# A change to a kernel

A Trainium2 kernel in Tile for eight cores. Each change is traced through the code before it is run; then its result is given, and at the end why.

## The inputs

From the reference program:

~~~python
D_MODEL = 1024
BATCH = 1
SEQ = 512
DEPTH = 1
D_MIX = D_MODEL
D_ATTN = D_MIX // 2
D_LRU = D_MIX - D_ATTN
HEAD_DIM = 64
N_ATTN_HEADS = D_ATTN // HEAD_DIM
N_LRU_BLOCKS = 8
LRU_BLOCK = D_LRU // N_LRU_BLOCKS
CONV_WIDTH = 4
RG_C = 8.0
MOBA_BLOCK = 256
MOBA_TOPK = 3
Q_CHUNK = 32
D_IN = 4 * D_ATTN + 2 * D_LRU
EPS = 1e-6
kernel_name = "hybrid_moba_rglru_adaln"
_drawn_inputs = setup_float32
def setup_float32(seed: int = 0) -> dict:
    key = jax.random.key(0)
    ks = jax.random.split(key, 20)
    f32 = jnp.float32
    L = DEPTH
    nrm = lambda k, shape, s: jax.random.normal(k, shape, f32) * s
    u = jax.random.uniform(ks[13], (L, D_LRU), f32, 0.9, 0.999)
    a0 = u ** (1.0 / RG_C)
    return {
        "x": jax.random.normal(ks[0], (BATCH, SEQ, D_MODEL), f32),
        "c": jax.random.normal(ks[1], (BATCH, D_MODEL), f32),
        "norm_w": 1.0 + nrm(ks[2], (L, D_MODEL), 0.05),
        "ada_w": nrm(ks[3], (L, D_MODEL, 3 * D_MODEL), D_MODEL ** -0.5),
        "ada_b": nrm(ks[4], (L, 3 * D_MODEL), 0.01),
        "w_in": nrm(ks[5], (L, D_MODEL, D_IN), D_MODEL ** -0.5),
        "conv_w": nrm(ks[6], (L, CONV_WIDTH, D_LRU), CONV_WIDTH ** -0.5),
        "conv_b": nrm(ks[7], (L, D_LRU), 0.01),
        "rg_a_w": nrm(ks[8], (L, N_LRU_BLOCKS, LRU_BLOCK, LRU_BLOCK), LRU_BLOCK ** -0.5),
        "rg_a_b": nrm(ks[9], (L, D_LRU), 0.01),
        "rg_x_w": nrm(ks[10], (L, N_LRU_BLOCKS, LRU_BLOCK, LRU_BLOCK), LRU_BLOCK ** -0.5),
        "rg_x_b": nrm(ks[11], (L, D_LRU), 0.01),
        "rg_lambda": jnp.log(a0) - jnp.log1p(-a0),
        "attn_out_norm_w": 1.0 + nrm(ks[14], (L, D_ATTN), 0.05),
        "lru_out_norm_w": 1.0 + nrm(ks[15], (L, D_LRU), 0.05),
        "w_out": nrm(ks[16], (L, D_MIX, D_MODEL), D_MIX ** -0.5),
        "final_norm_w": 1.0 + nrm(ks[17], (D_MODEL,), 0.05),
    }
def setup_float32(seed=0):
    import zlib
    import numpy as np
    out = dict(_drawn_inputs(seed))
    spreads = {}
    factors = {'ada_b': 4.631,
     'conv_b': 8.0,
     'rg_a_b': 59.939,
     'rg_x_b': 23.333,
     'attn_out_norm_w': 3.379,
     'lru_out_norm_w': 3.894}
    for name, (base, spread) in spreads.items():
        noise = np.random.default_rng([zlib.crc32(name.encode()), seed]).standard_normal(out[name].shape)
        drawn = base * np.exp(spread * noise) if base else spread * noise
        out[name] = __import__('jax').numpy.asarray(drawn.astype(out[name].dtype))
    for name, factor in factors.items():
        out[name] = (out[name] * factor).astype(out[name].dtype)
    return out
def setup_inputs():
    return {k: jnp.asarray(v).astype(jnp.bfloat16) for k, v in setup_float32(0).items()}
~~~

## The kernel

This version passes the check below. Lines that stand in the diff are not repeated here, as marked.

~~~python
# ... lines 1 to 5 stand in the diff
AF = mybir.ActivationFunctionType
BF = mybir.dt.bfloat16
F32 = mybir.dt.float32
AX = mybir.AxisListType
R8 = ("core_a", "core_b", "hbm")
# ... lines 11 to 16 stand in the diff
        "c": (None, R8),
        "ada_w": (None, R8, None),
        "conv_w": (None, None, R8),
        "conv_b": (None, R8),
        "rg_a_w": (None, R8, None, None),
        "rg_x_w": (None, R8, None, None),
        "rg_a_b": (None, R8),
        "rg_x_b": (None, R8),
        "rg_lambda": (None, R8),
# ... lines 26 to 40 stand in the diff
    aug = []
    for h in range(8):
        s = 2.0 ** -(h + 1)
# ... lines 44 to 115 stand in the diff
        xssb = st([128, 1], BF, "xssb")
        xssl = st([128, 1], BF, "xssl")
# ... lines 118 to 162 stand in the diff
        V.tensor_scalar_mul(lA[:], rg[:], cv[:, 41:42])
        gbp = ps.tile([128, 2], F32, name="gbp", tag="b5")
        for g in range(2):
            for h in range(2):
                T.matmul(gbp[64 * h:64 * h + 64, g:g + 1], lhsT=rg[0:64, 64 * g:64 * g + 64], rhs=cvb[0:64, :],
# ... lines 168 to 331 stand in the diff
        rz = st([128, 1], F32, "rz")
        S.activation(rz[:], zsp[:], AF.Ln, scale=1.0 / 1024, bias=eps[:])
        S.activation(rz[:], rz[:], AF.Exp, scale=-0.5)
        of = st([128, 512], BF, "of")
        V.tensor_scalar_mul(of[:, 0:256], op[:, 0:256], rz[:])
        S.activation(of[:, 256:512], op[:, 256:512], AF.Copy, scale=rz[:])
        og = st([128, 8, 512], BF, "og")
        with tc.collective(replica_groups=G, shared_outs=[og[:]], sems=1) as cc:
            i1 = cc.remote_dma_broadcast_einops(og[:], of[:], remote_sem=cc.sems[0], repeat="R p f -> S p R f")
            cc.wait_inc(cc.sems[0], i1, acquire=[og[:]])
        ov = out[0].rearrange("(r t) (h f) -> h t r f", r=8, h=2)
        for h in range(2):
            nc.sync.dma_start(out=ov[h], in_=og[64 * h:64 * h + 64, :, :])
~~~

## The check

Each version is built for the chip and then run in the instruction-level simulator with its race detector on. The run must end, and the outputs must be finite and agree with the reference within bounds. A version can fail by a data race, a semaphore race, a deadlock, NaN or inf, wrong values, a read of memory that it has not written, or a refusal by the build. The simulator fills memory that was never written with NaN and refuses most reads of bytes that still belong to an earlier tile. Tile gives a tile its slot at its first write; tiles of one tag take their slots in the order in which the code first writes them, while other ready work may be reordered; a deadlock over slots is found when the kernel is built.

## Change 1, to the kernel above

~~~diff
--- before.py
+++ after.py
@@ -1,5 +1,6 @@
 import numpy as np
 import ml_dtypes
+from contextlib import ExitStack
 from concourse import mybir
 import concourse.bass as bass
 AL = mybir.AluOpType
@@ -11,6 +12,8 @@
 G = [list(range(8))]
 NEG = -1.0e30
 EPS = 1e-6
+LNEXP = "natural_log_exp_and_others"
+SIGT = "sigmoid_and_others"
 def input_shard_spec():
     return {
         "x": (None, R8, None),
@@ -26,15 +29,7 @@
         "attn_out_norm_w": (None, R8),
         "lru_out_norm_w": (None, R8),
     }
-def _tables():
-    bf = ml_dtypes.bfloat16
-    i = np.arange(128)
-    ident = np.eye(128, dtype=np.float32)
-    mq = np.where(i[:, None] >= i[None, :], 0.0, NEG)
-    mk = mq.T
-    bones = ((i[:, None] // 64) == (i[None, :] // 64)).astype(np.float32)
-    pair = ((i[:, None] // 2) == (i[None, :] // 2)).astype(np.float32)
-    consts = np.concatenate([ident, mq, mk, bones, pair], axis=1).astype(bf)
+def _alibi_rows():
     pos = np.arange(512)
     hi, lo = (pos // 256) * 256.0, pos % 256.0
     one = np.ones(512)
@@ -44,72 +39,83 @@
         q = np.stack([one, one, -s * hi, -s * lo])
         k = np.stack([s * hi, s * lo, one, one])
         aug.append(np.stack([q, k], axis=1))
-    return consts, np.stack(aug).astype(bf)
+    return np.stack(aug).astype(ml_dtypes.bfloat16)
 def kernel(tc, ins, outs):
     nc = tc.nc
     V, S, P, T = nc.vector, nc.scalar, nc.gpsimd, nc.tensor
     out = outs[0]
-    consts_np, aug_np = _tables()
-    consts_d = nc.inline_tensor(consts_np, name="ctab")
-    aug_d = nc.inline_tensor(aug_np, name="augtab")
-    from contextlib import ExitStack
+    aug_d = nc.inline_tensor(_alibi_rows(), name="augtab")
     with ExitStack() as es:
         sb = es.enter_context(tc.sbuf_pool(name="sb", bufs=1))
         ps = es.enter_context(tc.psum_pool(name="ps", bufs=1))
+        pid_s = nc.sync.partition_id()
+        pid_a = S.partition_id()
+        es.enter_context(tc.manual_schedule())
         def st(shape, dt, name):
             return sb.tile(shape, dt, name=name)
-        pid = S.partition_id()
         xs = st([128, 512], BF, "xs")
-        nc.sync.dma_start(out=xs[:], in_=ins["x"][0].rearrange("t (h f) -> (t h) f", h=2))
         aw = st([128, 3072], BF, "aw")
-        nc.sync.dma_start(out=aw[:, 0:2048], in_=ins["ada_w"][0][:, 0:2048])
-        cst = st([128, 640], BF, "cst")
-        P.dma_start(out=cst[:], in_=consts_d[:, :])
-        cc_ = st([128, 1], BF, "ccol")
-        S.dma_start(out=cc_[:], in_=ins["c"][0].rearrange("(p o) -> p o", o=1))
+        ccol = st([128, 1], BF, "ccol")
         wi = st([128, 6, 8, 64], BF, "wi")
-        wv = ins["w_in"][0].rearrange("(k p) (s h d) -> s h p k d", p=128, s=6, h=8)
-        for s_ in (4, 2, 0, 1, 3, 5):
-            S.dma_start(out=wi[:, s_], in_=wv[s_][bass.ds(pid, 1)][0])
-        nc.sync.dma_start(out=aw[:, 2048:3072], in_=ins["ada_w"][0][:, 2048:3072])
-        ident, mq, mk = cst[:, 0:128], cst[:, 128:256], cst[:, 256:384]
-        bones, pair = cst[:, 384:512], cst[:, 512:640]
         qT = st([68, 512], BF, "qT")
         kT = st([68, 512], BF, "kT")
-        S.dma_start(out=qT[64:68, :], in_=aug_d[bass.ds(pid, 1), :, 0, :][0])
-        S.dma_start(out=kT[64:68, :], in_=aug_d[bass.ds(pid, 1), :, 1, :][0])
         sv = st([64, 128], BF, "sv")
-        V.memset(sv[:], 0.0)
-        P.dma_start(out=sv[0:24, :], in_=ins["ada_b"][0].rearrange("(g p) -> g p", p=128))
-        P.dma_start(out=sv[24:32, :], in_=ins["norm_w"][0].rearrange("(g p) -> g p", p=128))
-        P.dma_start(out=sv[32:40, :], in_=ins["final_norm_w"].rearrange("(g p) -> g p", p=128))
-        P.dma_start(out=sv[40:42, :], in_=ins["conv_w"][0].rearrange("(a b) d -> a (b d)", a=2))
-        for i, n in enumerate(["conv_b", "rg_a_b", "rg_x_b", "rg_lambda"]):
-            nc.sync.dma_start(out=sv[42 + i:43 + i, :].rearrange("o (r d) -> o r d", r=2),
-                              in_=ins[n][0:1, :].unsqueeze(1).to_broadcast([1, 2, 64]))
-        nc.sync.dma_start(out=sv[46:47, 0:64], in_=ins["attn_out_norm_w"][0:1, :])
-        nc.sync.dma_start(out=sv[46:47, 64:128], in_=ins["lru_out_norm_w"][0:1, :])
         rg = st([128, 192], BF, "rg")
-        for h in range(2):
-            P.dma_start(out=rg[64 * h:64 * h + 64, 0:64], in_=ins["rg_a_w"][0, 0])
-            P.dma_start(out=rg[64 * h:64 * h + 64, 64:128], in_=ins["rg_x_w"][0, 0])
         wo = st([128, 8, 1024], BF, "wo")
-        for h in range(2):
-            for q in range(2):
+        ident = st([128, 128], BF, "ident")
+        mq = st([128, 128], BF, "mq")
+        mk = st([128, 128], BF, "mk")
+        bones = st([128, 128], BF, "bones")
+        pair = st([128, 128], BF, "pair")
+        onesb = st([128, 128], BF, "onesb")
+        wz = st([128, 512], BF, "wz")
+        wv = ins["w_in"][0].rearrange("(k p) (s h d) -> s h p k d", p=128, s=6, h=8)
+        def load_wi(s):
+            nc.sync.dma_start(out=wi[:, s], in_=wv[s][bass.ds(pid_s, 1)][0])
+        nc.sync.dma_start(out=xs[:], in_=ins["x"][0].rearrange("t (h f) -> (t h) f", h=2))
+        nc.sync.dma_start(out=aw[:, 0:1024], in_=ins["ada_w"][0][:, 0:1024])
+        nc.sync.dma_start(out=aw[:, 1024:2048], in_=ins["ada_w"][0][:, 1024:2048])
+        for s in (4, 0, 1, 5, 3, 2):
+            load_wi(s)
+        nc.sync.dma_start(out=aw[:, 2048:3072], in_=ins["ada_w"][0][:, 2048:3072])
+        for q in range(2):
+            for h in range(2):
                 nc.sync.dma_start(
                     out=wo[64 * h:64 * h + 64, 4 * q:4 * q + 4, :],
                     in_=ins["w_out"][0][512 * h + 256 * q:512 * h + 256 * q + 256, :].rearrange("(r d) c -> d r c", d=64))
-        t1 = st([128, 1], F32, "t1")
-        S.activation(t1[:], cc_[:], AF.Exp, scale=-1.0)
-        V.tensor_scalar_add(t1[:], t1[:], 1.0)
-        V.reciprocal(t1[:], t1[:])
-        sc = st([128, 1], BF, "sc")
-        V.tensor_mul(sc[:], t1[:], cc_[:])
-        mps = ps.tile([128, 64], F32, name="mps", tag="b0")
-        for g in range(24):
-            T.matmul(mps[:, g:g + 1], lhsT=aw[:, 128 * g:128 * g + 128], rhs=sc[:], start=True, stop=True)
-        m1 = st([128, 24], F32, "m1")
-        V.tensor_copy(m1[:], mps[:, 0:24])
+        S.dma_start(out=ccol[:], in_=ins["c"][0].rearrange("(p o) -> p o", o=1))
+        S.dma_start(out=sv[0:24, :], in_=ins["ada_b"][0].rearrange("(g p) -> g p", p=128))
+        S.dma_start(out=sv[24:32, :], in_=ins["norm_w"][0].rearrange("(g p) -> g p", p=128))
+        S.preload_act_table_set(LNEXP)
+        V.memset(wz[:], 0.0)
+        V.memset(onesb[:], 1.0)
+        P.memset(ident[:], 0.0)
+        P.affine_select(ident[:], ident[:], pattern=[[-1, 128]], compare_op=AL.not_equal, fill=1.0, base=0, channel_multiplier=1)
+        P.affine_select(pair[:].rearrange("p (c e) -> p c e", e=2), onesb[:].rearrange("p (c e) -> p c e", e=2),
+                        pattern=[[-2, 64], [0, 2]], compare_op=AL.is_ge, fill=0.0, base=0, channel_multiplier=1)
+        P.affine_select(pair[:].rearrange("p (c e) -> p c e", e=2), pair[:].rearrange("p (c e) -> p c e", e=2),
+                        pattern=[[2, 64], [0, 2]], compare_op=AL.is_ge, fill=0.0, base=1, channel_multiplier=-1)
+        for t, n in ((0, "rg_a_w"), (1, "rg_x_w")):
+            for h in range(2):
+                P.dma_start(out=rg[64 * h:64 * h + 64, 64 * t:64 * t + 64], in_=ins[n][0, 0])
+        eps = st([128, 1], F32, "eps")
+        V.memset(eps[:], EPS)
+        tiny = st([128, 1], F32, "tiny")
+        V.memset(tiny[:], 2.0 ** -60)
+        lnh = st([128, 1], F32, "lnh")
+        V.memset(lnh[:], float(0.5 * np.log(2.0)))
+        x2 = st([128, 516], BF, "x2")
+        V.memset(x2[:, 0:4], 0.0)
+        V.memset(bones[:], 0.0)
+        V.memset(bones[0:64, 0:64], 1.0)
+        V.memset(bones[64:128, 64:128], 1.0)
+        vn = st([128, 4, 65], BF, "vn")
+        V.memset(vn[:, :, 64:65], 1.0)
+        wps = ps.tile([128, 512], F32, name="wps", tag="b0")
+        def warm(n, cols=512):
+            for _ in range(n):
+                T.matmul(wps[:, 0:cols], lhsT=wz[:, 0:128], rhs=wz[:, 0:cols], start=True, stop=True)
+        warm(7)
         sq = st([128, 512], BF, "sq")
         xss = st([128, 1], F32, "xss")
         S.activation(sq[:], xs[:], AF.Square, accum_out=xss[:])
@@ -118,45 +124,83 @@
         V.tensor_copy(xssb[:], xss[:])
         V.tensor_sub(xssl[:], xss[:], xssb[:])
         sps = ps.tile([128, 1], F32, name="sps", tag="b1")
-        T.matmul(sps[:], lhsT=pair, rhs=xssb[:], start=True, stop=False)
-        T.matmul(sps[:], lhsT=pair, rhs=xssl[:], start=False, stop=True)
-        eps = st([128, 1], F32, "eps")
-        V.memset(eps[:], EPS)
-        lnh = st([128, 1], F32, "lnh")
-        V.memset(lnh[:], float(np.log(0.5)))
+        T.matmul(sps[:], lhsT=pair[:], rhs=xssb[:], start=True, stop=False)
+        T.matmul(sps[:], lhsT=pair[:], rhs=xssl[:], start=False, stop=True)
+        t1 = st([128, 1], F32, "t1")
+        S.activation(t1[:], ccol[:], AF.Exp, scale=-1.0)
         rx = st([128, 1], F32, "rx")
         S.activation(rx[:], sps[:], AF.Ln, scale=1.0 / 1024, bias=eps[:])
         S.activation(rx[:], rx[:], AF.Exp, scale=-0.5)
+        V.tensor_scalar_add(t1[:], t1[:], 1.0)
+        V.reciprocal(t1[:], t1[:])
+        sc = st([128, 1], BF, "sc")
+        V.tensor_mul(sc[:], t1[:], ccol[:])
         xh = st([128, 512], BF, "xh")
         V.tensor_scalar_mul(xh[:], xs[:], rx[:])
         xtp = ps.tile([128, 4, 64, 2], BF, name="xtp", tag="b2")
         for q in range(4):
-            T.transpose(xtp[:, q].rearrange("p t h -> p (t h)"), xh[:, 128 * q:128 * q + 128], ident)
+            T.transpose(xtp[:, q].rearrange("p t h -> p (t h)"), xh[:, 128 * q:128 * q + 128], ident[:])
         xht = st([128, 2, 4, 64], BF, "xht")
+        V.tensor_copy(xht[:, 0], xtp[:, :, :, 0])
+        S.copy(xht[:, 1], xtp[:, :, :, 1])
+        mps = ps.tile([128, 64], F32, name="mps", tag="b3")
+        for g in range(16):
+            T.matmul(mps[:, g:g + 1], lhsT=aw[:, 128 * g:128 * g + 128], rhs=sc[:], start=True, stop=True)
+        m1 = st([128, 16], F32, "m1")
+        V.tensor_copy(m1[:], mps[:, 0:16])
+        e1 = st([128, 8, 16], F32, "e1")
+        xg = [st([128, 8, 256], BF, f"xg{i}") for i in range(2)]
+        with tc.collective(replica_groups=G, shared_outs=[e1[:], xg[0][:], xg[1][:]], sems=3) as cc:
+            i2 = [cc.remote_dma_broadcast_einops(xg[0][:], xht[:, 0].rearrange("p q t -> p (q t)"),
+                                                 remote_sem=cc.sems[1], repeat="R p f -> S p R f")]
+            i1 = cc.remote_dma_broadcast_einops(e1[:], m1[:], remote_sem=cc.sems[0], repeat="R p f -> S p R f")
+            i2.append(cc.remote_dma_broadcast_einops(xg[1][:], xht[:, 1].rearrange("p q t -> p (q t)"),
+                                                     remote_sem=cc.sems[2], repeat="R p f -> S p R f"))
+            cc.wait_inc(cc.sems[0], i1, acquire=[e1[:]])
+            for i in range(2):
+                cc.wait_inc(cc.sems[1 + i], i2[i], acquire=[xg[i][:]])
+        S.dma_start(out=qT[64:68, :], in_=aug_d[bass.ds(pid_a, 1), :, 0, :][0])
+        S.dma_start(out=kT[64:68, :], in_=aug_d[bass.ds(pid_a, 1), :, 1, :][0])
+        P.dma_start(out=sv[40:42, :], in_=ins["conv_w"][0].rearrange("(a b) d -> a (b d)", a=2))
+        for i, n in enumerate(["conv_b", "rg_a_b", "rg_x_b", "rg_lambda"]):
+            P.dma_start(out=sv[42 + i:43 + i, :].rearrange("o (r d) -> o r d", r=2),
+                        in_=ins[n][0:1, :].unsqueeze(1).to_broadcast([1, 2, 64]))
+        svp = ps.tile([128, 32], BF, name="svp", tag="b4")
+        T.transpose(svp[:], sv[0:32, :], ident[0:32, 0:32])
+        cv = st([128, 64], F32, "cv")
+        V.tensor_copy(cv[:, 0:32], svp[:])
+        warm(8)
+        md = st([128, 24], F32, "md")
+        V.tensor_reduce(md[:, 0:16], e1[:].rearrange("p r g -> p g r"), axis=AX.X, op=AL.add)
+        V.tensor_add(md[:, 0:16], md[:, 0:16], cv[:, 0:16])
+        sca = st([128, 8], F32, "sca")
+        V.scalar_tensor_tensor(sca[:], md[:, 8:16], 1.0, cv[:, 24:32], op0=AL.add, op1=AL.mult)
+        hT = [st([128, 512], BF, f"hT{k}") for k in range(8)]
+        for k in (0, 1, 2, 3, 4, 5, 6, 7):
+            o = hT[k][:].rearrange("p (r t) -> p r t", r=8)
+            i_ = xg[k // 4][:].rearrange("p r (k t) -> p r k t", k=4)[:, :, k % 4]
+            if k in (2, 5, 7):
+                S.activation(o, i_, AF.Identity, scale=sca[:, k:k + 1], bias=md[:, k:k + 1])
+            else:
+                V.tensor_scalar(o, i_, sca[:, k:k + 1], md[:, k:k + 1], op0=AL.mult, op1=AL.add)
+        P.dma_start(out=sv[32:40, :], in_=ins["final_norm_w"].rearrange("(g p) -> g p", p=128))
+        P.dma_start(out=sv[46:47, 0:64], in_=ins["attn_out_norm_w"][0:1, :])
+        P.dma_start(out=sv[46:47, 64:128], in_=ins["lru_out_norm_w"][0:1, :])
+        V.memset(mq[:], 0.0)
+        P.affine_select(mq[:], mq[:], pattern=[[-1, 128]], compare_op=AL.is_ge, fill=NEG, base=0, channel_multiplier=1)
+        V.memset(mk[:], 0.0)
+        P.affine_select(mk[:], mk[:], pattern=[[1, 128]], compare_op=AL.is_ge, fill=NEG, base=0, channel_multiplier=-1)
+        pl = ps.tile([128, 512], F32, name="pl", tag="b1")
+        for k in range(8):
+            for i in range(2):
+                T.matmul(pl[64 * i:64 * i + 64, :], lhsT=wi[:, 4, k, :], rhs=hT[k][:], start=(k == 0), stop=(k == 7))
+        svq = ps.tile([128, 32], BF, name="svq", tag="b4")
+        T.transpose(svq[:, 0:15], sv[32:47, :], ident[32:47, 32:47])
+        V.tensor_copy(cv[:, 32:47], svq[:, 0:15])
+        cvb = st([128, 1], BF, "cvb")
+        V.tensor_copy(cvb[:], svq[:, 10:11])
         for h in range(2):
-            V.tensor_copy(xht[:, h], xtp[:, :, :, h])
-        xrp = ps.tile([128, 4, 64, 2], BF, name="xrp", tag="b3")
-        for q in range(4):
-            T.transpose(xrp[:, q].rearrange("p t h -> p (t h)"), xs[:, 128 * q:128 * q + 128], ident)
-        xrt = st([128, 2, 4, 64], BF, "xrt")
-        for h in range(2):
-            S.copy(xrt[:, h], xrp[:, :, :, h])
-        e1 = st([128, 8, 24], F32, "e1")
-        xg = st([128, 8, 512], BF, "xg")
-        with tc.collective(replica_groups=G, shared_outs=[e1[:], xg[:]], sems=2) as cc:
-            i1 = cc.remote_dma_broadcast_einops(e1[:], m1[:], remote_sem=cc.sems[0], repeat="R p f -> S p R f")
-            i2 = cc.remote_dma_broadcast_einops(xg[:], xht[:].rearrange("p h q t -> p (h q t)"),
-                                                remote_sem=cc.sems[1], repeat="R p f -> S p R f")
-            cc.wait_inc(cc.sems[0], i1, acquire=[e1[:]])
-            cc.wait_inc(cc.sems[1], i2, acquire=[xg[:]])
-        svp = ps.tile([128, 64], BF, name="svp", tag="b4")
-        T.transpose(svp[:], sv[:], ident[0:64, 0:64])
-        cv = st([128, 64], F32, "cv")
-        V.tensor_copy(cv[:], svp[:])
-        cvb = st([128, 1], BF, "cvb")
-        V.tensor_copy(cvb[:], svp[:, 42:43])
-        for h in range(2):
-            V.tensor_copy(rg[64 * h:64 * h + 64, 128:192], cst[64 * h:64 * h + 64, 64 * h:64 * h + 64])
+            P.tensor_copy(rg[64 * h:64 * h + 64, 128:192], ident[64 * h:64 * h + 64, 64 * h:64 * h + 64])
         lB = st([128, 192], BF, "lB")
         lA = st([128, 192], BF, "lA")
         V.tensor_scalar_mul(lB[:], rg[:], cv[:, 40:41])
@@ -168,164 +212,174 @@
                          start=True, stop=True)
         gb = st([128, 2], F32, "gb")
         V.tensor_add(gb[:], gbp[:], cv[:, 43:45])
-        V.tensor_scalar_mul(gb[:], gb[:], 0.5)
         ab = st([128, 1], F32, "ab")
         S.activation(ab[:], cv[:, 45:46], AF.Abs)
         S.activation(ab[:], ab[:], AF.Exp, scale=-1.0)
         S.activation(ab[:], ab[:], AF.Ln, bias=1.0)
+        S.preload_act_table_set(SIGT)
         mn = st([128, 1], F32, "mn")
         V.tensor_scalar(mn[:], cv[:, 45:46], -1.0, 0.0, op0=AL.mult, op1=AL.max)
         V.tensor_add(mn[:], mn[:], ab[:])
-        p4 = st([128, 1], F32, "p4")
-        n4 = st([128, 1], F32, "n4")
-        V.tensor_scalar_mul(p4[:], mn[:], 4.0)
-        V.tensor_scalar_mul(n4[:], mn[:], -4.0)
-        nwh = st([128, 1], F32, "nwh")
-        V.tensor_scalar_mul(nwh[:], cv[:, 46:47], 0.5)
+        p8 = st([128, 1], F32, "p8")
+        n8 = st([128, 1], F32, "n8")
+        V.tensor_scalar_mul(p8[:], mn[:], 8.0)
+        V.tensor_scalar_mul(n8[:], mn[:], -8.0)
         dgf = st([128, 8, 128], BF, "dgf")
         for m in range(8):
-            P.tensor_scalar_mul(dgf[:, m], ident, cv[:, 32 + m:33 + m])
-        onesb = st([128, 128], BF, "onesb")
-        V.memset(onesb[:], 1.0)
-        md = st([128, 24], F32, "md")
-        V.tensor_reduce(md[:], e1[:].rearrange("p r g -> p g r"), axis=AX.X, op=AL.add)
-        V.tensor_add(md[:], md[:], cv[:, 0:24])
-        sca = st([128, 8], F32, "sca")
-        V.tensor_scalar_add(sca[:], md[:, 8:16], 1.0)
-        V.tensor_mul(sca[:], sca[:], cv[:, 24:32])
-        hT = st([128, 8, 512], BF, "hT")
-        xgv = xg[:].rearrange("p r (k t) -> p r k t", k=8)
+            P.tensor_scalar(dgf[:, m], ident[:], cv[:, 32 + m:33 + m], 1.0, op0=AL.mult, op1=AL.mult)
+        V.tensor_copy(x2[0:64, 4:516], pl[0:64, :])
+        S.copy(x2[64:128, 3:515], pl[64:128, :])
+        pq = ps.tile([128, 512], F32, name="pq", tag="b2")
         for k in range(8):
-            o = hT[:, k].rearrange("p (r t) -> p r t", r=8)
-            if k % 3 == 2:
-                S.activation(o, xgv[:, :, k], AF.Identity, scale=sca[:, k:k + 1], bias=md[:, k:k + 1])
-            else:
-                V.tensor_scalar(o, xgv[:, :, k], sca[:, k:k + 1], md[:, k:k + 1], op0=AL.mult, op1=AL.add)
-        def proj(tag, s0, s1):
-            p = ps.tile([128, 512], F32, name="pj" + tag, tag=tag)
-            for i, s in enumerate((s0, s1)):
-                for k in range(8):
-                    T.matmul(p[64 * i:64 * i + 64, :], lhsT=wi[:, s, k, :], rhs=hT[:, k], start=(k == 0), stop=(k == 7))
-            return p
-        pl = proj("b6", 2, 4)
-        pq = proj("b7", 0, 1)
-        pz = proj("b5", 3, 5)
-        x2 = st([128, 516], BF, "x2")
-        V.memset(x2[:, 0:4], 0.0)
-        V.tensor_copy(x2[0:64, 4:516], pl[64:128, :])
-        S.copy(x2[64:128, 3:515], pl[64:128, :])
-        vT = st([64, 512], BF, "vT")
-        V.tensor_copy(vT[:], pl[0:64, :])
-        S.mul(qT[0:64, :], pq[0:64, :], 0.125)
-        S.copy(kT[0:64, :], pq[64:128, :])
-        gp = ps.tile([128, 2, 256], F32, name="gp", tag="b0")
-        xcp = ps.tile([128, 256], F32, name="xcp", tag="b1")
+            for i in range(2):
+                T.matmul(pq[64 * i:64 * i + 64, :], lhsT=wi[:, i, k, :], rhs=hT[k][:], start=(k == 0), stop=(k == 7))
+        gp = ps.tile([128, 2, 256], F32, name="gp", tag="b5")
+        xcp = ps.tile([128, 256], F32, name="xcp", tag="b6")
         for g in range(3):
             for h in range(2):
                 dst = (gp[64 * h:64 * h + 64, g, :] if g < 2 else xcp[64 * h:64 * h + 64, :])
                 T.matmul(dst, lhsT=lA[:, 64 * g:64 * g + 64], rhs=x2[:, 256 * h + 3:256 * h + 259], start=True, stop=False)
                 T.matmul(dst, lhsT=lB[:, 64 * g:64 * g + 64], rhs=x2[:, 256 * h + 1:256 * h + 257], start=False, stop=True)
-        thr = st([128, 256], F32, "thr")
-        thi = st([128, 256], F32, "thi")
-        S.activation(thr[:], gp[:, 0], AF.Tanh, scale=0.5, bias=gb[:, 0:1])
-        S.activation(thi[:], gp[:, 1], AF.Tanh, scale=0.5, bias=gb[:, 1:2])
-        xc = st([128, 256], F32, "xc")
-        V.tensor_scalar_add(xc[:], xcp[:], cv[:, 42:43])
+        sgr = st([128, 256], F32, "sgr")
+        sgi = st([128, 256], F32, "sgi")
+        S.activation(sgr[:], gp[:, 0], AF.Sigmoid, bias=gb[:, 0:1])
+        tn = st([128, 256], F32, "tn")
+        S.activation(tn[:], sgr[:], AF.Tanh, scale=p8[:])
+        S.activation(sgi[:], gp[:, 1], AF.Sigmoid, bias=gb[:, 1:2])
+        ix = st([128, 256], F32, "ix")
+        V.scalar_tensor_tensor(ix[:], xcp[:], cv[:, 42:43], sgi[:], op0=AL.add, op1=AL.mult)
+        V.tensor_scalar_mul(qT[0:64, :], pq[0:64, :], 0.125)
+        S.copy(kT[0:64, :], pq[64:128, :])
+        pz = ps.tile([128, 512], F32, name="pz", tag="b3")
+        for k in range(8):
+            for i in range(2):
+                T.matmul(pz[64 * i:64 * i + 64, :], lhsT=wi[:, 3 + 2 * i, k, :], rhs=hT[k][:], start=(k == 0), stop=(k == 7))
+        sz = st([128, 512], BF, "sz")
+        S.activation(sz[:], pz[:], AF.Sigmoid)
+        S.preload_act_table_set(LNEXP)
+        gz = st([128, 512], BF, "gz")
+        nm = st([128, 4], F32, "nm")
+        dg = st([128, 4, 128], BF, "dg")
+        pt = st([128, 4, 4, 128], BF, "pt")
+        stags = {3: "b7", 2: "b1", 1: "b7", 0: "b1"}
+        ttags = {3: "b2", 2: "b4", 1: "b2", 0: "b4"}
+        sps_, tps_ = {}, {}
+        def scores(i):
+            sp = sps_[i] = ps.tile([128, 512], F32, name=f"sp{i}", tag=stags[i])
+            n = 128 * (i + 1)
+            T.matmul(sp[:, 0:n], lhsT=qT[:, 128 * i:128 * i + 128], rhs=kT[:, 0:n], start=True, stop=False)
+            T.matmul(sp[:, n - 128:n], lhsT=ident[:], rhs=mq[:], start=False, stop=True)
+            V.tensor_reduce(nm[:, i:i + 1], sp[:, 0:n], axis=AX.X, op=AL.max, negate=True)
+            V.tensor_scalar_mul(dg[:, i], ident[:], nm[:, i:i + 1])
+        def scoresT(i):
+            tp = tps_[i] = ps.tile([128, 4, 128], F32, name=f"tp{i}", tag=ttags[i])
+            for j in range(i + 1):
+                T.matmul(tp[:, j], lhsT=kT[:, 128 * j:128 * j + 128], rhs=qT[:, 128 * i:128 * i + 128], start=True, stop=False)
+                if j == i:
+                    T.matmul(tp[:, j], lhsT=ident[:], rhs=mk[:], start=False, stop=False)
+                T.matmul(tp[:, j], lhsT=onesb[:], rhs=dg[:, i], start=False, stop=True)
+            S.activation(pt[:, i, 0:i + 1], tp[:, 0:i + 1], AF.Exp)
+        scores(3)
+        l1 = st([128, 256], F32, "l1")
+        l2 = st([128, 256], F32, "l2")
+        S.activation(l1[:], tn[:], AF.Ln, bias=tiny[:])
+        S.activation(l2[:], tn[:], AF.Ln, bias=1.0)
+        V.tensor_sub(l1[:], l1[:], l2[:])
         la = st([128, 256], F32, "la")
-        S.activation(la[:], thr[:], AF.Exp, scale=n4[:], bias=n4[:])
-        tn = st([128, 256], F32, "tn")
-        S.activation(tn[:], thr[:], AF.Tanh, scale=p4[:], bias=p4[:])
-        thz = st([128, 512], BF, "thz")
-        S.activation(thz[:], pz[:], AF.Tanh, scale=0.5)
-        zs = st([128, 512], BF, "zs")
-        S.activation(zs[:], pz[:], AF.Copy, scale=nwh[:])
-        gz = st([128, 512], BF, "gz")
-        V.scalar_tensor_tensor(gz[:], thz[:], 1.0, zs[:], op0=AL.add, op1=AL.mult)
-        a2 = st([128, 256], F32, "a2")
-        P.tensor_mul(a2[:], la[:], la[:])
-        w = st([128, 256], F32, "w")
-        V.scalar_tensor_tensor(w[:], a2[:], 1.0, tn[:], op0=AL.add, op1=AL.mult)
-        V.tensor_scalar_max(w[:], w[:], 2.0 ** -60)
-        S.activation(w[:], w[:], AF.Ln)
-        S.activation(w[:], w[:], AF.Exp, scale=0.5, bias=lnh[:])
-        ix = st([128, 256], F32, "ix")
-        V.scalar_tensor_tensor(ix[:], thi[:], 1.0, xc[:], op0=AL.add, op1=AL.mult)
+        S.activation(la[:], sgr[:], AF.Exp, scale=n8[:])
+        S.activation(l1[:], l1[:], AF.Exp, scale=0.5, bias=lnh[:])
+        scores(2)
+        vp = ps.tile([128, 4, 64], F32, name="vp", tag="b0")
+        for j in range(4):
+            for k in range(8):
+                T.matmul(vp[:, j], lhsT=hT[k][:, 128 * j:128 * j + 128], rhs=wi[:, 2, k, :], start=(k == 0), stop=(k == 7))
+        scoresT(3)
         bb = st([128, 256], F32, "bb")
-        V.tensor_mul(bb[:], w[:], ix[:])
+        V.tensor_mul(bb[:], l1[:], ix[:])
         hh = st([128, 256], F32, "hh")
         V.tensor_tensor_scan(hh[0:64, :], la[0:64, :], bb[0:64, :], 0.0, op0=AL.mult, op1=AL.add)
         h0 = st([128, 1], F32, "h0")
+        scores(1)
+        V.tensor_copy(vn[:, :, 0:64], vp[:])
+        scoresT(2)
+        scores(0)
+        scoresT(1)
+        scoresT(0)
         V.tensor_copy(h0[64:128, :], hh[0:64, 255:256])
         V.tensor_tensor_scan(hh[64:128, :], la[64:128, :], bb[64:128, :], h0[64:128, :], op0=AL.mult, op1=AL.add)
-        vtp = ps.tile([128, 4, 64], BF, name="vtp", tag="b4")
-        for j in range(4):
-            T.transpose(vtp[:, j], vT[:, 128 * j:128 * j + 128], ident[0:64, 0:64])
-        vn = st([128, 4, 128], BF, "vn")
-        V.memset(vn[:, :, 64:128], 1.0)
-        V.tensor_copy(vn[:, :, 0:64], vtp[:])
-        pv = ps.tile([128, 512], F32, name="pv", tag="b6")
-        nm = st([128, 4], F32, "nm")
-        dg = st([128, 4, 128], BF, "dg")
-        pt = st([128, 4, 4, 128], BF, "pt")
-        stags = {3: "b2", 2: "b3", 1: "b2", 0: "b3"}
-        ttags = {3: "b7", 2: "b5", 1: "b7", 0: "b5"}
+        V.tensor_mul(gz[:], pz[:], sz[:])
+        pv = ps.tile([128, 4, 65], F32, name="pv", tag="b6")
         for i in (3, 2, 1, 0):
-            sp = ps.tile([128, 512], F32, name=f"sp{i}", tag=stags[i])
-            n = 128 * (i + 1)
-            T.matmul(sp[:, 0:n], lhsT=qT[:, 128 * i:128 * i + 128], rhs=kT[:, 0:n], start=True, stop=False)
-            T.matmul(sp[:, n - 128:n], lhsT=ident, rhs=mq, start=False, stop=True)
-            V.tensor_reduce(nm[:, i:i + 1], sp[:, 0:n], axis=AX.X, op=AL.max, negate=True)
-            V.tensor_scalar_mul(dg[:, i], ident, nm[:, i:i + 1])
-            tp = ps.tile([128, 4, 128], F32, name=f"tp{i}", tag=ttags[i])
             for j in range(i + 1):
-                T.matmul(tp[:, j], lhsT=kT[:, 128 * j:128 * j + 128], rhs=qT[:, 128 * i:128 * i + 128], start=True, stop=False)
-                if j == i:
-                    T.matmul(tp[:, j], lhsT=ident, rhs=mk, start=False, stop=False)
-                T.matmul(tp[:, j], lhsT=onesb[:], rhs=dg[:, i], start=False, stop=True)
-            S.activation(pt[:, i, 0:i + 1], tp[:, 0:i + 1], AF.Exp)
-            for j in range(i + 1):
-                T.matmul(pv[:, 128 * i:128 * i + 128], lhsT=vn[:, j], rhs=pt[:, i, j], start=(j == 0), stop=(j == i))
-        rc = st([64, 512], F32, "rc")
-        V.reciprocal(rc[:], pv[64:128, :])
-        ya = st([64, 512], BF, "ya")
-        V.tensor_mul(ya[:], pv[0:64, :], rc[:])
+                T.matmul(pv[:, i], lhsT=pt[:, i, j], rhs=vn[:, j], start=(j == 0), stop=(j == i))
+        rc = st([128, 4, 1], F32, "rc")
+        V.reciprocal(rc[:], pv[:, :, 64:65])
+        yq = st([128, 4, 64], BF, "yq")
+        V.tensor_mul(yq[:], pv[:, :, 0:64], rc[:].to_broadcast([128, 4, 64]))
+        yt = ps.tile([64, 512], BF, name="yt", tag="b5")
+        for i in range(4):
+            T.transpose(yt[:, 128 * i:128 * i + 128], yq[:, i], ident[:])
         pay = st([128, 8, 2, 64], BF, "pay")
-        V.tensor_mul(pay[0:64, :, 0], ya[:].rearrange("p (s t) -> p s t", s=8), gz[0:64, :].rearrange("p (s t) -> p s t", s=8))
-        S.activation(pay[0:64, :, 1], ya[:].rearrange("p (s t) -> p s t", s=8), AF.Square)
+        nw = cv[:, 46:47]
         for h in range(2):
             hv = hh[64 * h:64 * h + 64, :].rearrange("p (s t) -> p s t", s=4)
             gv = gz[64:128, 256 * h:256 * h + 256].rearrange("p (s t) -> p s t", s=4)
-            V.tensor_mul(pay[64:128, 4 * h:4 * h + 4, 0], hv, gv)
+            V.scalar_tensor_tensor(pay[64:128, 4 * h:4 * h + 4, 0], hv, cv[64 * h:64 * h + 64, 46:47] if h else nw[64:128],
+                                   gv, op0=AL.mult, op1=AL.mult) if h else \
+                V.scalar_tensor_tensor(pay[64:128, 0:4, 0], gv, nw[64:128], hv, op0=AL.mult, op1=AL.mult)
             S.activation(pay[64:128, 4 * h:4 * h + 4, 1], hv, AF.Square)
+        yv = yt[:].rearrange("p (s t) -> p s t", s=8)
+        S.activation(pay[0:64, :, 1], yv, AF.Square)
+        V.scalar_tensor_tensor(pay[0:64, :, 0], yv, nw[0:64], gz[0:64, :].rearrange("p (s t) -> p s t", s=8),
+                               op0=AL.mult, op1=AL.mult)
         yr = st([128, 8, 2, 64], BF, "yr")
         with tc.collective(replica_groups=G, shared_outs=[yr[:]], sems=1) as cc:
             i1 = cc.remote_dma_broadcast_einops(yr[:].rearrange("p s a t -> p s (a t)"), pay[:].rearrange("p s a t -> p s (a t)"),
                                                 remote_sem=cc.sems[0], rearrange="R p S f -> S p R f")
             cc.wait_inc(cc.sems[0], i1, acquire=[yr[:]])
-        ssp = ps.tile([128, 64], F32, name="ssp", tag="b0")
+        for g in range(16, 24):
+            T.matmul(mps[:, g:g + 1], lhsT=aw[:, 128 * g:128 * g + 128], rhs=sc[:], start=True, stop=True)
+        m2 = st([128, 8], F32, "m2")
+        V.tensor_copy(m2[:], mps[:, 16:24])
+        e2 = st([128, 8, 8], F32, "e2")
+        with tc.collective(replica_groups=G, shared_outs=[e2[:]], sems=1) as cc:
+            i1 = cc.remote_dma_broadcast_einops(e2[:], m2[:], remote_sem=cc.sems[0], repeat="R p f -> S p R f")
+            cc.wait_inc(cc.sems[0], i1, acquire=[e2[:]])
+        xrp = ps.tile([128, 4, 64, 2], BF, name="xrp", tag="b7")
+        for q in range(4):
+            T.transpose(xrp[:, q].rearrange("p t h -> p (t h)"), xs[:, 128 * q:128 * q + 128], ident[:])
+        xrt = st([128, 2, 4, 64], BF, "xrt")
+        for h in range(2):
+            S.copy(xrt[:, h], xrp[:, :, :, h])
+        ssp = ps.tile([128, 64], F32, name="ssp", tag="b1")
         for r in range(8):
-            T.matmul(ssp[:], lhsT=bones, rhs=yr[:, r, 1], start=(r == 0), stop=(r == 7))
+            T.matmul(ssp[:], lhsT=bones[:], rhs=yr[:, r, 1], start=(r == 0), stop=(r == 7))
         rs = st([128, 64], F32, "rs")
         S.activation(rs[:], ssp[:], AF.Ln, scale=1.0 / 512, bias=eps[:])
         rsb = st([128, 64], BF, "rsb")
         S.activation(rsb[:], rs[:], AF.Exp, scale=-0.5)
         yn = st([128, 8, 64], BF, "yn")
         V.tensor_mul(yn[:], yr[:, :, 0], rsb[:].unsqueeze(1).to_broadcast([128, 8, 64]))
-        zp = ps.tile([128, 8, 64], F32, name="zp", tag="b1")
+        V.tensor_reduce(md[:, 16:24], e2[:].rearrange("p r g -> p g r"), axis=AX.X, op=AL.add)
+        V.tensor_add(md[:, 16:24], md[:, 16:24], cv[:, 16:24])
+        zp = [ps.tile([128, 4, 64], F32, name=f"zp{i}", tag=t) for i, t in ((0, "b2"), (1, "b4"))]
         z = st([128, 8, 64], BF, "z")
         zq = st([128, 8, 64], BF, "zq")
-        op = ps.tile([128, 512], F32, name="op", tag="b2")
-        zsp = ps.tile([128, 1], F32, name="zsp", tag="b3")
+        op = ps.tile([128, 512], F32, name="op", tag="b5")
+        zsp = ps.tile([128, 1], F32, name="zsp", tag="b6")
         xrv = xrt[:].rearrange("p h q t -> p (h q) t")
-        for m in range(8):
-            for r in range(8):
-                T.matmul(zp[:, m], lhsT=wo[:, r, 128 * m:128 * m + 128], rhs=yn[:, r], start=(r == 0), stop=(r == 7))
-        for m in range(8):
-            V.scalar_tensor_tensor(z[:, m], zp[:, m], md[:, 16 + m:17 + m], xrv[:, m], op0=AL.mult, op1=AL.add)
-            hf, q = m // 4, m % 4
-            T.matmul(op[64 * hf:64 * hf + 64, 128 * q:128 * q + 128], lhsT=z[:, m], rhs=dgf[:, m], start=True, stop=True)
         for hf in range(2):
+            for m in range(4 * hf, 4 * hf + 4):
+                for r in range(8):
+                    T.matmul(zp[hf][:, m - 4 * hf], lhsT=wo[:, r, 128 * m:128 * m + 128], rhs=yn[:, r], start=(r == 0), stop=(r == 7))
+        for hf in range(2):
+            for m in range(4 * hf, 4 * hf + 4):
+                V.scalar_tensor_tensor(z[:, m], zp[hf][:, m - 4 * hf], md[:, 16 + m:17 + m], xrv[:, m], op0=AL.mult, op1=AL.add)
             S.activation(zq[:, 4 * hf:4 * hf + 4], z[:, 4 * hf:4 * hf + 4], AF.Square)
+        for hf in range(2):
+            for m in range(4 * hf, 4 * hf + 4):
+                q = m % 4
+                T.matmul(op[64 * hf:64 * hf + 64, 128 * q:128 * q + 128], lhsT=z[:, m], rhs=dgf[:, m], start=True, stop=True)
         for hf in range(2):
             for m in range(8):
                 T.matmul(zsp[64 * hf:64 * hf + 64, :], lhsT=zq[:, m], rhs=onesb[:, 0:1], start=(m == 0), stop=(m == 7))
~~~

### Trace

1. Hunks in order.
 - Imports, `LNEXP` and `SIGT`; `_tables` shrinks to `_alibi_rows`.
 - Loads: new queues, `tc.manual_schedule()`, on-chip `ident`, `mq`, `mk`, `bones`, `pair`; no memset of `sv`; `wps` on b0 for `warm`.
 - Front: `mps` moves to b3 with columns 0..15; `e1` is [128,8,16]; `xg` splits in two; three semaphores; `svp` and `svq` on b4; `hT` is a list; `pl` on b1.
 - Gates: sigmoid in place of tanh, `p8`/`n8`; `pq` b2, `gp` b5, `xcp` b6, `pz` b3.
 - Attention: `sp` on b7/b1, `tp` on b2/b4, `vp` b0, `pv` [128,4,65] b6, `yt` b5.
 - Tail: `mps` columns 16..23, `m2`, `e2`, one more collective; `xrp` b7, `ssp` b1, `zp` b2/b4, `op` b5, `zsp` b6.

2. On-chip constants. `ident` is 0 kept where p-f is not 0, filled with 1 on the diagonal. `pair` keeps 1 where p-2c >= 0 and then where 1-p+2c >= 0, so c = p//2: p=0 gives c=0, p=65 gives c=32, p=127 gives c=63. `mq` keeps 0 where p >= f and `mk` where f >= p, matching the removed table and its transpose. `bones` gets two 64-square blocks. All lie in SBUF, so GpSimd may write them. Closed.

3. Is an unwritten row of `sv` transposed, now that the memset is gone? The first transpose takes rows 0..31: `sv[0:24]` and `sv[24:32]` are loaded. The second takes 32..46: 32..39 `final_norm_w`, 40..41 `conv_w`, 42..45 by the loop, 46 in two halves. All 15 rows are there before `svq`. Its count of 15 is odd; the Trainium skill's PSUM page says an odd 2-byte transpose zeroes the half-word after the last element, here column 15, which no line reads. `cv` is read up to column 46. Closed by `V.tensor_copy(cv[:, 32:47], svq[:, 0:15])`.

4. Conv edges. `x2` columns 0..3 are zeroed; the lower half gets 4..515, the upper 3..514. The widest reads are `256*h+3` to 259+256 = 515 exclusive, so column 514 is last. Column 515 of the upper half is never read. Closed.

5. Recurrence values. With u = 8·mn·sigmoid, `tn` = tanh(u) and `la` = exp(-u). Then 1-a² = 2·tn/(1+tn), and exp(0.5·(ln tn - ln(1+tn)) + 0.5·ln 2) is its root. `tiny` keeps the logarithm finite. `ix` has the full sigmoid, so no half is missing. `gz` = z·sigmoid(z), and the norm weight moves to `pay`. Same result as before.

6. Accumulation groups. `pl`, `pq` and `pz` interleave i=0 and i=1 inside k, at partitions 0..63 and 64..127. These are different quadrants, so `start` at k=0 for i=1 leaves the bits of i=0 alone. In `tp`, `vp`, `pv` and `zp` each group closes before the next opens in the same bank. Closed.

7. Operands. `V.scalar_tensor_tensor(pay[64:128, 0:4, 0], gv, nw[64:128], hv, ...)` has SBUF inputs starting at 64 and 0. The Trainium skill says the compiler back end refuses different start partitions for `scalar_tensor_tensor` and for `tensor_tensor` alike. The removed `V.tensor_mul(pay[64:128, 4 * h:4 * h + 4, 0], hv, gv)` had the same pair at h=0 in a version that passed this check, so that refusal is evidently not applied in this build. The hang between a mixed-quadrant instruction and a later one is ordered by Tile. Other two-input operations take at most one PSUM tensor: `gz` from `pz` and `sz`, `pay[0:64]` from `yt` and `gz`.

8. Slots, tag by tag, each with one buffer.
 - b0: `wps`, then `vp`; the last `warm(8)` is written before `vp`.
 - b1: `sps`, `pl`, `sp2`, `sp0`, `ssp`; `pl` is last read by the two `x2` copies, before `sp2`.
 - b2: `xtp`, `pq`, `tp3`, `tp1`, `zp0`; `pq` is read into `qT` and `kT` before `tp3`.
 - b4: `svp`, `svq`, `tp2`, `tp0`, `zp1`; each is read before the next.
 - b5: `gbp`, `gp`, `yt`, `op`; b6: `xcp`, `pv`, `zsp`; b7: `sp3`, `sp1`, `xrp`; each is read out first.
 - b3: `mps`, then `pz`. This one needs a closer look.

9. When does `mps` release b3? It is created with `tag="b3"` and first written by `for g in range(16)`; `V.tensor_copy(m1[:], mps[:, 0:16])` reads it. Next in the tag is `pz = ps.tile([128, 512], F32, name="pz", tag="b3")`, first written by the k=0, i=0 matmul. After the `yr` collective the code goes back to the old tile: `T.matmul(mps[:, g:g + 1], ...)` for g=16..23, then `V.tensor_copy(m2[:], mps[:, 16:24])`. There is no new `ps.tile` between. A tile's release waits on all of its accessors, so `mps` holds b3 until the `m2` copy ends.

10. Can the late accesses run ahead of `pz`? Their data would allow it: they need only `aw` and `sc`, both ready early. Free reordering could hoist eight matmuls and one copy, free b3 and then start `pz`. But the same change enters `tc.manual_schedule()` before any of this, and the placement of `warm`, the score stages and the interleaved scans only makes sense if the written order is kept. Under that order the TensorE stream has `pz` k=0 before g=16.

11. The cycle: the first `pz` matmul waits for b3; b3 waits for the `m2` copy; that copy waits for the matmuls of g=16..23; those stand behind `pz` on TensorE. The Vector side closes it as well, since `V.tensor_mul(gz[:], pz[:], sz[:])` stands before `V.tensor_copy(m2[:], mps[:, 16:24])`. The first trip of the `pz` loop cannot get its bank, on any timing.

12. Could this instead be a read of another tile's bytes? That needs `pz` to take b3 while `mps` still has accessors. The slot is handed over only at a release, so the wait is met first, at build.

13. The rest. `e1`, `xg[0]` and `xg[1]` each have their own semaphore in the first collective, and `yr` and `e2` have one each in their own contexts. `md[:, 16:24]` is written from `e2` before the `z` loop reads it. `m1` of 16 columns matches `e1`. The `Sigmoid` and `Tanh` calls lie between the loads of `SIGT` and `LNEXP`. No second fault appears.

14. Weighing. Values, row coverage, groups and operands hold. One fault stands: `mps` is used again after `pz` has claimed its single b3 slot, under a kept program order. It is certain if `manual_schedule` keeps that order; the one doubt is whether it still lets the late `mps` matmuls move ahead. The forecast is a slot deadlock, found when the kernel is built.

Verdict before the run: it deadlocks (chance of passing: 8 in 100).

### Result

The version deadlocked.

~~~text
concourse.bass_interp.DeadlockException: Deadlock detected!
Tile pz_383 (needed by I-384, InstMatmult from kernel.py::256) is waiting for a slot of tag 'b3' of pool 'ps' (bufs=1); all of that tag's slots are held by mps_202.
If the tiles on a line above must be live at the same time, raise bufs= for their tag or give some of them another tag.
Core 0, ins I-385, InstMatmult from kernel.py::256 deadlocked waiting for instruction I-384, InstMatmult from kernel.py::256 to start in instruction I-385
Core 0, ins I-386, InstMatmult from kernel.py::256 deadlocked waiting for instruction I-385, InstMatmult from kernel.py::256 to start in instruction I-386
Core 0, ins I-390, InstMatmult from kernel.py::256 deadlocked waiting for instruction I-389, InstMatmult from kernels/tile_own_1
~~~

## Trying a fix

Steps 9 to 11 of the trace found it: `pz_383`, needed by I-384 at `kernel.py::256`, waits for the one `b3` slot that `mps_202` holds. The lines for I-385, I-386 and I-390 are matmuls behind it; the last is cut. Columns 16..23 need a tile after `pz`.

~~~diff
--- before.py
+++ after.py
@@ -338,8 +338,9 @@
                                                 remote_sem=cc.sems[0], rearrange="R p S f -> S p R f")
             cc.wait_inc(cc.sems[0], i1, acquire=[yr[:]])
+        mps2 = ps.tile([128, 8], F32, name="mps2", tag="b3")
         for g in range(16, 24):
-            T.matmul(mps[:, g:g + 1], lhsT=aw[:, 128 * g:128 * g + 128], rhs=sc[:], start=True, stop=True)
+            T.matmul(mps2[:, g - 16:g - 15], lhsT=aw[:, 128 * g:128 * g + 128], rhs=sc[:], start=True, stop=True)
         m2 = st([128, 8], F32, "m2")
-        V.tensor_copy(m2[:], mps[:, 16:24])
+        V.tensor_copy(m2[:], mps2[:, 0:8])
         e2 = st([128, 8, 8], F32, "e2")
         with tc.collective(replica_groups=G, shared_outs=[e2[:]], sems=1) as cc:
~~~

`mps` now ends at the `m1` copy, before `pz`, and `pz` ends at the `gz` product, before `mps2`. Every wait for b3 points backward in the written order. Eight columns are written and the same eight copied, so no unwritten word is read, and no bank is added. The remaining risk is a fault that the deadlock hid, such as the `e2` exchange or the mixed-partition `pay` product; the other tags show no late reuse. Chance of passing: 80 in 100.

The patched version passed the check.

The pass confirms that the late use of `mps` was the only fault the check meets; the patched version was not run on a chip. The patch cures the fault, keeps the late exchange and gives up nothing of the change. "Columns 16..23 need a tile after `pz`" is too strong: writing and copying them before the first `pz` matmul would also free `b3`. No other printed tag needs mending.

## Why change 1 failed

The deciding rule comes from the language's release of tiles, and the message bears it out: a tile keeps its slot until its last accessor, even if that accessor is written after the first write of the next tile of the tag. In the kernel before the change, all 24 columns of `mps` were written and copied into `m1` before `gp`, the next tile of `b0`.

On a chip. The build stops while the instructions are being ordered, so no program exists and nothing reaches a chip.

The trace in hindsight. Steps 9 and 11 decided it, and the message and the pass of the patched version confirm them. Step 10 was partly a guess, since it inferred from the name `tc.manual_schedule()` and from the placement of `warm`, the score stages and the scans that the written order is kept; step 11's "on any timing" rests on it, and step 14 kept the doubt open. The message settles it for this pair: the late `mps` accesses were not moved ahead of `pz`. Step 7's "evidently not applied in this build" is an inference; the patched version keeps `gv` at partition 64 with `hv` at 0 for h=0, and this check accepted it.

To carry over. When a change splits a tile's use into an early and a late part, or moves it to another tag, list every access to that tile and check that none is written after the first write of the next tile of the same single-slot tag, at least where instructions keep their written order.
